# A change to a kernel

A Trainium2 kernel in raw Bass for eight cores. Each change is traced through the code before it is run; then its result is given, and at the end why.

## The inputs

From the reference program:

~~~python
D_MODEL = 1024
BATCH = 16
SEQ = 2048
DEPTH = 2
MEM_LEN = 256
N_MIXERS = 2
N_RET_LAYERS = (DEPTH + 1) // 2
N_CONV_LAYERS = DEPTH // 2
MIX_WIDTH = 2 * D_MODEL
XATTN_HEADS = 4
XATTN_WIDTH = MIX_WIDTH // 4
XATTN_HEAD_DIM = XATTN_WIDTH // XATTN_HEADS
BRANCH_WIDTH = MIX_WIDTH - XATTN_WIDTH
RET_HEADS = 8
RET_QK_DIM = D_MODEL // RET_HEADS
RET_V_DIM = BRANCH_WIDTH // RET_HEADS
CHUNK = 128
CONV_WIDTH = 31
ROPE_BASE = 10000.0
EPS = 1e-6
RET_IN_WIDTH = 2 * D_MODEL + BRANCH_WIDTH + XATTN_WIDTH + MIX_WIDTH
CONV_IN_WIDTH = 2 * BRANCH_WIDTH + XATTN_WIDTH + MIX_WIDTH
def setup_inputs(seed: int = 0) -> dict:
    key = jax.random.key(seed)
    ks = jax.random.split(key, 20)
    f32 = jnp.float32
    nrm = lambda k, shape, scale: jax.random.normal(k, shape, f32) * scale
    x = jax.random.normal(ks[0], (BATCH, SEQ, D_MODEL), f32)
    mem = jax.random.normal(ks[1], (BATCH, MEM_LEN, D_MODEL), f32)
    offset = jax.random.randint(ks[2], (BATCH, 1), 0, 1024, dtype=jnp.int32)
    positions = offset + jnp.arange(SEQ, dtype=jnp.int32)[None, :]
    return {
        "x": x,
        "mem": mem,
        "positions": positions,
        "mem_norm_g": 1.0 + nrm(ks[3], (D_MODEL,), 0.02),
        "w_mem_kv": nrm(ks[4], (D_MODEL, 2 * XATTN_WIDTH), D_MODEL ** -0.5),
        "norm_pre_g": 1.0 + nrm(ks[5], (DEPTH, D_MODEL), 0.02),
        "norm_post_g": 1.0 + nrm(ks[6], (DEPTH, D_MODEL), 0.02),
        "ret_w_in": nrm(ks[7], (N_RET_LAYERS, D_MODEL, RET_IN_WIDTH), D_MODEL ** -0.5),
        "ret_w_out": nrm(ks[8], (N_RET_LAYERS, MIX_WIDTH, D_MODEL), MIX_WIDTH ** -0.5),
        "conv_w_in": nrm(ks[9], (N_CONV_LAYERS, D_MODEL, CONV_IN_WIDTH), D_MODEL ** -0.5),
        "conv_dw_w": nrm(ks[10], (N_CONV_LAYERS, CONV_WIDTH, BRANCH_WIDTH), CONV_WIDTH ** -0.5),
        "conv_dw_b": nrm(ks[11], (N_CONV_LAYERS, BRANCH_WIDTH), 0.02),
        "conv_ln_g": 1.0 + nrm(ks[12], (N_CONV_LAYERS, BRANCH_WIDTH), 0.02),
        "conv_ln_b": nrm(ks[13], (N_CONV_LAYERS, BRANCH_WIDTH), 0.02),
        "conv_w_out": nrm(ks[14], (N_CONV_LAYERS, MIX_WIDTH, D_MODEL), MIX_WIDTH ** -0.5),
    }
~~~

## The kernel

This version passes the check below. Parts that the changes do not touch are left out, as marked.

~~~python
import math
import numpy as np
from contextlib import ExitStack
import concourse.bass as bass
import concourse.mybir as mybir
from concourse.bass_utils import run_bass_kernel_spmd
F32 = mybir.dt.float32
BF16 = mybir.dt.bfloat16
I32 = mybir.dt.int32
AF = mybir.ActivationFunctionType
ALU = mybir.AluOpType
AX = mybir.AxisListType
D = 1024
# ... lines 14 to 19 left out
NCH = 4
T = NCH * 128
RET_IN = 6144
CONV_IN = 5632
KB = 1024
# ... lines 25 to 33 left out
class Tally:
# ... lines 35 to 40 left out
    def up(self, name, key):
        self.total[name] = self.total.get(name, 0) + 1
        self.now[name, key] = self.total[name]
    def at(self, name, key):
        return 1 if self.known is None else self.known[name, key]
    def full(self, key):
        return (0, 1) if self.known is None else self.known_banks[key][:2]
    def empty(self, key):
        return (0, 1) if self.known is None else self.known_banks[key][2:]
# ... lines 50 to 77 left out
def emit(nc, N, nseq, seqlen):
    ngs = seqlen // T
    ng = nseq * ngs
# ... lines 81 to 83 left out
    def din(name, shape, dt=F32):
        return nc.dram_tensor(name, list(shape), dt, kind="ExternalInput").ap()
# ... lines 86 to 101 left out
    win_s = [nc.dram_tensor("win0_s", [12, 128, 8, 512], BF16).ap(),
             nc.dram_tensor("win1_s", [11, 128, 8, 512], BF16).ap()]
    wout_s = [nc.dram_tensor("wout0_s", [2, 128, 16, 512], BF16).ap(),
              nc.dram_tensor("wout1_s", [2, 128, 16, 512], BF16).ap()]
    glu_s = nc.dram_tensor("glu_s", [2, 12, 128, T + 32], BF16).ap()
    with ExitStack() as st:
        def sb(name, shape, dtype):
            return st.enter_context(nc.sbuf_tensor(name, list(shape), dtype))
        def sem(name):
            return st.enter_context(nc.semaphore(name))
# ... lines 112 to 140 left out
        ab = [a16((44 + i) * KB, T) for i in range(2)]
        R = [a16(40 * KB + 4 * RW * 2 * i, 4 * RW).rearrange("p (c w) -> p c w", c=4) for i in range(2)]
        Pb = [[a16((o + 2 * i) * KB, 4 * MEM).rearrange("p (h m) -> p h m", h=4) for i in range(2)] for o in (28, 49)]
        PT = [a16(o * KB, 8 * T).rearrange("p (x t) -> p x t", x=8) for o in (36, 32)]
        otmp = a32(37 * KB, D)
# ... lines 146 to 152 stand in the diff
                for i in range(n):
                    wo_off[L][first + i] = (at + i) * KB
        def Wo(L, nb, m):
            return a16(wo_off[L][16 * nb + m], 512)
        xqT = sb("xqT", [128, 4, T], BF16)
        oT = xqT
        yT = sb("yT", [128, 16, T], BF16)
# ... lines 160 to 185 left out
        def bank(i):
            return psum[:, i, :]
# ... lines 188 to 204 left out
        s_full = [sem(f"bank_full{b}") for b in range(8)]
# ... lines 206 to 213 left out
        for L in range(2):
            for b in range(12 - L):
                s_cast["in", L, b] = sem(f"win{L}_cast{b}")
            for b in range(2):
                s_cast["out", L, b] = sem(f"wout{L}_cast{b}")
# ... lines 219 to 224 stand in the diff
        s_ang = sem("rope_angle")
        s_sin = sem("rope_sin")
# ... lines 227 to 234 left out
        s_nm = sem("minus_mean")
        s_yt = sem("y_block")
        s_yl = sem("y_ln_block")
# ... lines 238 to 241 left out
        s_act = sem("ln_silu")
# ... lines 243 to 265 left out
        def last_tile(w):
# ... lines 267 to 269 left out
            if kind == "in0":
# ... lines 271 to 274 left out
                return ("xq", 0, g, 3) if b == 7 else ("gt", 0, g, 4 * (b - 8) + 3)
            if b < 6:
                return ("g", g, 2 * b + 1)
            return ("xq", 1, g, 3) if b == 6 else ("gt", 1, g, 4 * (b - 7) + 3)
        def full(key):
            b, n = N.full(key)
            return s_full[b], n
        def empty(key):
            b, n = N.empty(key)
# ... lines 284 to 292 stand in the diff
            @block.tensor
            def tensor_program(t):
# ... lines 295 to 298 left out
                def fill(key, b, pair=False):
                    banks = (b, b + 1) if pair else (b,)
                    for i in sorted({owed[x] for x in banks if x in owed}):
                        t.wait_ge(s_free[i[0]], i[1])
                    freed[b] += 1
                    for x in banks:
                        owed[x] = (b, freed[b])
                    filled[banks[-1]] += 1
                    N.banks[key] = (banks[-1], filled[banks[-1]], b, freed[b])
                def next_of_two():
                    ring[0] += 1
                    return ring[0] % 2
# ... lines 311 to 326 left out
                def norm_transposes(L, g, c):
                    b = 2 + c % 2
                    t.wait_ge(s_hb, N.at("hb", (L, g, c)))
                    fill(("tr", L, g, c), b)
                    transposes(b, hb[c % 2], 8).then_inc(s_full[b], 1)
                def queries_keys(g):
                    i = 0
                    for blk in range(4):
                        w = ("in0", g, blk)
# ... lines 336 to 342 stand in the diff
                                    c == 0, c == 3).then_inc(s_full[b], 1)
                def mem_queries0(g):
                    w = ("in0", g, 7)
                    for j in range(4):
                        fill(("xq", 0, g, j), j)
                        project(bank(j), w, lambda k: wk(w, k)[:, j * 128:(j + 1) * 128], lambda k: hT[:, k, :],
                                j == 0, j == 3).then_inc(s_full[j], 1)
                def mem_keys_values(s):
                    for mc in range(2):
                        t.wait_ge(s_hb, N.at("hb", ("mem", s, mc)))
                        fill(("tr", "mem", s, mc), 4 + mc)
                        transposes(4 + mc, hb[mc], 8).then_inc(s_full[4 + mc], 1)
                    for mc in range(2):
                        t.wait_ge(*empty(("tr", "mem", s, mc)))
                    w = ("kv", s, 0)
                    for h in range(4):
                        b = 6 + h % 2
                        fill(("kT", s, h), b)
                        project(bank(b)[:, 0:MEM], w, lambda k: wk(w, k)[:, h * 128:(h + 1) * 128],
                                lambda k: memT[:, k, :], h == 0, h == 3).then_inc(s_full[b], 1)
                    w2 = ("kv", s, 1)
                    for mc in range(2):
                        b = 4 + mc
                        fill(("v", s, mc), b)
                        project(bank(b), w2, lambda k: memT[:, k, mc * 128:(mc + 1) * 128], lambda k: wk(w2, k),
                                mc == 0, mc == 1).then_inc(s_full[b], 1)
                def value(g, i):
# ... lines 370 to 373 left out
                    project(bank(b), w, lambda k: hT[:, k, c * 128:(c + 1) * 128], lambda k: wk(w, k),
                            c == 0, c == 3).then_inc(s_full[b], 1)
                def scores(L, g, c, b0):
                    if c == 0:
                        for j in range(4):
                            t.wait_ge(*empty(("xq", L, g, j)))
                        if L == 0 and g % ngs == 0:
                            for h in range(4):
                                t.wait_ge(*empty(("kT", g // ngs, h)))
                    for i in range(2):
# ... lines 384 to 388 left out
                        ins.then_inc(s_full[b0 + i], 1)
                def prob_transposes(L, g, c, b):
                    t.wait_ge(s_prob, N.at("prob", (L, g, c)))
                    fill(("pt", L, g, c), b)
                    transposes(b, Pb[L][c % 2].rearrange("p h m -> p (h m)"), 8).then_inc(s_full[b], 1)
                def mem_out(L, g, h, b):
                    if h == 0:
                        for c in range(NCH):
                            t.wait_ge(*empty(("pt", L, g, c)))
                        if L == 0 and g % ngs == 0:
                            for mc in range(2):
                                t.wait_ge(*empty(("v", g // ngs, mc)))
                    fill(("mo", L, g, h), b)
                    for mc in range(2):
                        ins = t.matmul(bank(b), lhsT=memv[:, mc, h * 128:(h + 1) * 128], rhs=PT[L][:, 2 * h + mc, :],
                                       start=(mc == 0), stop=(mc == 1))
                    ins.then_inc(s_full[b], 1)
                def gate(L, g, m):
                    w = (f"in{L}", g, 8 - L + m // 4)
                    b = next_of_two() if L == 0 else (0, 1, 6, 7)[m % 4]
                    fill(("gt", L, g, m), b)
                    project(bank(b), w, lambda k: wk(w, k)[:, (m % 4) * 128:(m % 4) * 128 + 128], lambda k: hT[:, k, :],
                            m % 4 == 0, m % 4 == 3).then_inc(s_full[b], 1)
                def head(g, c):
                    t.wait_ge(s_qk, N.at("qk", (g, 1, c)))
                    fill(("qT", g, c), 2)
                    transposes(2, Qb[:, c, :], 8).then_inc(s_full[2], 1)
                    t.wait_ge(s_qk, N.at("qk", (g, 3, c)))
                    fill(("kTr", g, c), 3)
                    transposes(3, Kb[:, c, :], 8).then_inc(s_full[3], 1)
                def inner_scores(g, c):
                    t.wait_ge(*empty(("qT", g, c)))
                    t.wait_ge(*empty(("kTr", g, c)))
                    for hh in range(2):
# ... lines 423 to 428 left out
                        ins.then_inc(s_full[b], 1)
                def half(g, c, hh):
                    ST = STb[2 * (c % 2) + hh]
                    ob = 4 + 2 * hh
                    t.wait_ge(*empty(("sc", g, c, hh)))
                    if hh == 0:
                        t.wait_ge(*empty(("vv", g, 2, c)))
                    if c or g % ngs:
                        t.wait_ge(s_stbf, N.at("stbf", (g, c, hh)))
                    else:
                        t.wait_ge(s_fill, N.at("fill", ("stbf", g)))
# ... lines 440 to 446 left out
                    ins.then_inc(s_full[ob + 1], 1)
                    for pp in range(2):
                        b = 2 + pp
                        fill(("d", g, c, hh, pp), b)
# ... lines 451 to 453 left out
                                           rhs=Vb[:, c, h * DV:(h + 1) * DV], start=True, stop=True)
                        ins.then_inc(s_full[b], 1)
# ... lines 456 to 483 stand in the diff
                    for j in range(4):
                        b = (0, 1, 4, 5)[j]
                        if part == 0:
                            fill(("xq", 1, g, j), b)
                        ins = project(bank(b)[:, lo:lo + 256], w, lambda k: wk(w, k)[:, j * 128:(j + 1) * 128],
                                      lambda k: hT[:, k, lo:lo + 256], part == 0 and j == 0, part == 1 and j == 3)
                        if part == 1:
                            ins.then_inc(s_full[b], 1)
                def up_and_gate(g, cb, part=None):
# ... lines 493 to 495 left out
                    for kind, b, col in (("u", bu, (cb % 2) * 128), ("g", bg, 256 + (cb % 2) * 128)):
# ... lines 497 to 501 left out
                        if part != 0:
                            ins.then_inc(s_full[b], 1)
                def conv(g, cb):
                    t.wait_ge(s_rep[cb % 2], 64 * (6 * g + cb // 2 + 1))
                    if g == 0 and cb == 0:
                        t.wait_ge(s_fill, N.at("fill", "taps"))
# ... lines 508 to 512 left out
                    ins.then_inc(s_full[4], 1)
                def ln_sums(g, cb):
# ... lines 515 to 518 left out
                    t.matmul(bank(5), lhsT=ones[:], rhs=ybb[cb % 2], start=(cb == 0), stop=(cb == 11)
                             ).then_inc(s_full[5] if cb == 11 else s_lst, 1)
# ... lines 521 to 523 left out
                    t.matmul(bank(3), lhsT=ones[:], rhs=ysqb[cb % 2], start=(cb == 0), stop=(cb == 11)
                             ).then_inc(s_full[3] if cb == 11 else s_lst, 1)
                    if cb < 11:
                        N.up("lst", (g, cb, 1))
                def values_and_memory(g):
                    def ms(c):
# ... lines 530 to 541 left out
                    ms(2)
# ... lines 543 to 545 left out
                    ms(3)
                    value(g, 8)
                    value(g, 9)
                    pt(2)
# ... lines 550 to 578 stand in the diff
                    out_chunk(0, g, 1)
                    out_chunk(0, g, 2)
                    norm_transposes(1, g, 0)
                    out_chunk(0, g, 3, between=1)
                def layer1(g):
                    for part in range(2):
# ... lines 585 to 587 left out
                        t.wait_ge(*empty(("tr", 1, g, 2 * part)))
                        t.wait_ge(*empty(("tr", 1, g, 2 * part + 1)))
                        mem_queries1(g, part)
                        up_and_gate(g, 0, part)
                    for step in range(16):
# ... lines 593 to 599 stand in the diff
                            scores(1, g, step - 1, 0)
                        if step == 7:
                            mem_out(1, g, 0, 0)
                            mem_out(1, g, 1, 1)
                        if step == 8:
                            mem_out(1, g, 2, 0)
                            mem_out(1, g, 3, 1)
                        if 0 <= step - 3 < 12:
# ... lines 608 to 624 stand in the diff
                for g, s, first in groups:
                    layer0(g, s, first)
                    layer1(g)
            @block.vector
            def vector_program(v):
                def stat_wait(key):
                    v.wait_ge(s_stat, N.at("stat", key))
                def rope_angles(g):
# ... lines 633 to 643 left out
                    for which, shift, red in ((1, 0.0, red_s), (0, math.pi / 2, red_c)):
                        v.tensor_scalar(out=red, in0=ang, scalar1=shift, scalar2=1.0 / TWO_PI,
                                        op0=ALU.add, op1=ALU.mult).then_inc(s_ang, 1)
# ... lines 647 to 652 left out
                        v.tensor_scalar(out=red, in0=rt, scalar1=-MAGIC, scalar2=-TWO_PI,
                                        op0=ALU.add, op1=ALU.mult).then_inc(s_ang, 1)
# ... lines 655 to 664 left out
                def mean_square(out, in_, key):
                    v.wait_ge(s_sq, N.at("sq", key))
                    v.tensor_scalar(out=out, in0=in_, scalar1=1.0 / D, scalar2=EPS,
                                    op0=ALU.mult, op1=ALU.add).then_inc(s_ms, 1)
                def normed(L, g, c):
                    b = N.full(("tr", L, g, c))[0]
                    v.wait_ge(*full(("tr", L, g, c)))
                    v.tensor_tensor(out=hT[:, :, c * 128:(c + 1) * 128],
                                    in0=bank16(b).rearrange("p (k t) -> p k t", k=8),
                                    in1=gpre[:, L, :].unsqueeze(2).broadcast_to([128, 8, 128]), op=ALU.mult
                                    ).then_inc(s_free[b], 1)
# ... lines 676 to 736 left out
                def mem_out(L, g, h):
                    b = N.full(("mo", L, g, h))[0]
                    v.wait_ge(*full(("mo", L, g, h)))
                    v.tensor_copy(out=oT[:, h, :], in_=bank(b)).then_inc(s_free[b], 1)
                def mem_gate(L, g):
                    for h in range(4):
                        v.wait_ge(*empty(("mo", L, g, h)))
                        v.wait_ge(*empty(("gt", L, g, 12 + h)))
                        ins = v.tensor_tensor(out=yT[:, 12 + h, :], in0=oT[:, h, :], in1=yT[:, 12 + h, :], op=ALU.mult)
                    ins.then_inc(s_yt, 1)
                    N.up("yt", (L, g, "mem"))
                def head(g, c):
                    v.wait_ge(*full(("qT", g, c)))
                    v.tensor_tensor(out=qT[c % 2], in0=bank16(2).rearrange("p (h t) -> p h t", h=NH),
                                    in1=xi[:], op=ALU.mult).then_inc(s_free[2], 1)
                def decay_mask(g, c):
                    for hh in range(2):
                        b = 2 + hh
                        v.wait_ge(*full(("sc", g, c, hh)))
                        v.tensor_tensor(out=STb[2 * (c % 2) + hh], in0=bank(b).rearrange("p (h t) -> p h t", h=4),
                                        in1=mask[:, 4 * hh:4 * hh + 4, :], op=ALU.mult).then_inc(s_free[b], 1)
# ... lines 758 to 773 left out
                def new_state(g, c, hh):
                    for pp in range(2):
                        b = 2 + pp
                        v.wait_ge(*full(("d", g, c, hh, pp)))
                        if pp == 0 and (c or g % ngs):
                            v.wait_ge(s_stbf, N.at("stbf", (g, c, hh)))
                        for n in (2 * pp, 2 * pp + 1):
                            h = 4 * hh + n
                            ins = v.scalar_tensor_tensor(out=state[:, h, :], in0=state[:, h, :], scalar=cdec[h],
                                                         in1=o_part(b, n % 2), op0=ALU.mult, op1=ALU.add)
                        ins.then_inc(s_free[b], 1)
                def minus_mean(g, c, hh):
                    i = 2 * (c % 2) + hh
                    v.wait_ge(s_rstd, N.at("rstd", ("o", g, c, hh)))
                    v.scalar_tensor_tensor(out=r_nm[i], in0=r_mv[i][:, :, 0], scalar=-1.0, in1=r_rs[i],
                                           op0=ALU.mult, op1=ALU.mult).then_inc(s_nm, 1)
                    N.up("nm", (g, c, hh))
                def tail(g, c):
                    for p in range(2):
                        b = N.full(("ont", g, c, p))[0]
                        v.wait_ge(*full(("ont", g, c, p)))
                        v.wait_ge(*empty(("gt", 0, g, 6 * p + 5)))
                        v.tensor_tensor(out=yT[:, 6 * p:6 * p + 6, c * 128:(c + 1) * 128],
                                        in0=bank16(b)[:, 0:768].rearrange("p (m t) -> p m t", m=6),
# ... lines 798 to 804 stand in the diff
                    v.wait_ge(*full(("op", L, g, c)))
                    if c:
                        v.wait_ge(s_res, N.at("res", (L, g, c - 1)))
                    v.tensor_tensor(out=otmp, in0=psum[:, b0:b0 + 2, :].rearrange("p a b -> p (a b)"),
                                    in1=gpost[:, L, :], op=ALU.mult).then_inc(s_free[b0], 1)
                    v.wait_ge(*empty(("op", L, g, c)))
                    v.wait_ge(s_rstd, N.at("rstd", ("op", L, g, c)))
                    v.scalar_tensor_tensor(out=Xg[:, c, :], in0=otmp, scalar=o_rs[c], in1=Xg[:, c, :],
                                           op0=ALU.mult, op1=ALU.add).then_inc(s_res, 1)
                    N.up("res", (L, g, c))
# ... lines 815 to 817 left out
                def glu(g, cb):
                    v.wait_ge(*full(("u", g, cb)))
                    v.wait_ge(*empty(("g", g, cb)))
# ... lines 821 to 823 left out
                    v.scalar_tensor_tensor(out=glub[cb % 3][:], in0=sigb[cb % 2], scalar=1.0, in1=bank(b),
                                           op0=ALU.add, op1=ALU.mult).then_inc(s_free[b], 1)
                def layer0(g, s, first):
# ... lines 827 to 851 left out
                    maximum(0, g, 3)
                    normalise(0, g, 2)
# ... lines 854 to 874 stand in the diff
                    out_chunk(0, g, 0)
                    row_scale(1, g, 0)
                    tail(g, 3)
                    out_chunk(0, g, 1)
                    row_scale(1, g, 1)
                    normed(1, g, 0)
                    out_chunk(0, g, 2)
                    row_scale(1, g, 2)
                    normed(1, g, 1)
                    out_chunk(0, g, 3)
# ... lines 885 to 887 left out
                def ln_stats(g):
                    v.wait_ge(*empty(("lm", g)))
                    v.tensor_tensor(out=VAR, in0=MEAN, in1=MEAN, op=ALU.mult).then_inc(s_ln, 1)
# ... lines 891 to 893 left out
                    v.scalar_tensor_tensor(out=NMR, in0=bank(3), scalar=1.0 / BW, in1=VAR,
                                           op0=ALU.mult, op1=ALU.subtract).then_inc(s_free[3], 1)
                    v.wait_ge(*empty(("lq", g)))
# ... lines 897 to 900 left out
                    v.scalar_tensor_tensor(out=NMR, in0=MEAN, scalar=-1.0, in1=RSTD, op0=ALU.mult, op1=ALU.mult
# ... lines 902 to 904 left out
                def ln_apply(g, cb):
                    z = zb[cb % 2]
                    if cb >= 2:
                        v.wait_ge(s_act, N.at("act", (g, cb - 2)))
                    v.tensor_tensor(out=z, in0=convT[:, cb, :], in1=RSTD, op=ALU.mult).then_inc(s_z, 1)
                    N.up("z", (g, cb, 0))
# ... lines 911 to 916 stand in the diff
                            normalise(1, g, step - 2)
                        glu(g, step)
# ... lines 919 to 922 left out
                        if step in (7, 8):
                            mem_out(1, g, 2 * (step - 7))
                            mem_out(1, g, 2 * (step - 7) + 1)
                    if g + 1 < ng:
                        mean_square(n_rs[0], n_ss[0], (0, g + 1, NCH - 1))
                        N.up("ms", (0, g + 1))
# ... lines 929 to 943 stand in the diff
                mean_square(n_rs[0], n_ss[0], (0, 0, NCH - 1))
                N.up("ms", (0, 0))
                for c in range(NCH):
                    normed(0, 0, c)
                for g, s, first in groups:
                    layer0(g, s, first)
                    layer1(g)
            @block.scalar
            def scalar_program(a):
# ... lines 953 to 974 left out
                def normed_rows(L, g, c):
                    a.wait_ge(s_rstd, N.at("rstd", (L, g, c) if L else (L, g)))
                    if c >= 2:
                        a.wait_ge(*full(("tr", L, g, c - 2)))
                    elif L == 0 and g:
                        a.wait_ge(*full(("tr", 1, g - 1, c + 2)))
                    elif L == 1 and g % ngs == 0:
                        a.wait_ge(*full(("tr", "mem", g // ngs, c)))
                    elif L == 1:
                        a.wait_ge(*full(("tr", 0, g, c + 2)))
                    a.activation(out=hb[c % 2][:], in_=X[g % 2][:, c, :], func=AF.Copy, scale=n_rs[L][:, c:c + 1]
                                 ).then_inc(s_hb, 1)
                    N.up("hb", (L, g, c))
                def mem_rows(s):
# ... lines 989 to 991 left out
                    for mc in range(2):
                        a.wait_ge(s_rstd, N.at("rstd", ("mem", s, mc)))
# ... lines 994 to 996 left out
                def mem_values(s):
                    for mc in range(2):
                        b = N.full(("v", s, mc))[0]
                        a.wait_ge(*full(("v", s, mc)))
                        a.activation(out=memv[:, mc, :], in_=bank(b), func=AF.Copy).then_inc(s_free[b], 1)
                def mem_queries(L, g):
                    for j in range(4):
                        b = N.full(("xq", L, g, j))[0]
                        a.wait_ge(*full(("xq", L, g, j)))
                        if L == 1 and j == 0:
                            a.wait_ge(s_yt, N.at("yt", (0, g, "mem")))
                        elif j == 0 and g:
                            a.wait_ge(s_yt, N.at("yt", (1, g - 1, "mem")))
                        a.activation(out=xqT[:, j, :], in_=bank(b), func=AF.Copy).then_inc(s_free[b], 1)
# ... lines 1011 to 1029 left out
                def gate(L, g, m):
                    b = N.full(("gt", L, g, m))[0]
                    a.wait_ge(*full(("gt", L, g, m)))
                    a.activation(out=yT[:, m, :], in_=bank(b), func=AF.Silu).then_inc(s_free[b], 1)
                def head(g, c):
                    a.wait_ge(*full(("kTr", g, c)))
                    a.activation(out=kT[c % 2], in_=bank16(3).rearrange("p (h t) -> p h t", h=NH), func=AF.Copy
                                 ).then_inc(s_free[3], 1)
                def keep_state(g, c, hh):
                    for pp in range(2):
                        a.wait_ge(*empty(("d", g, c, hh, pp)))
# ... lines 1041 to 1044 left out
                def group_norm(g, c, hh):
                    i, ob = 2 * (c % 2) + hh, 4 + 2 * hh
                    a.wait_ge(s_nm, N.at("nm", (g, c, hh)))
                    for n in range(4):
                        h = 4 * hh + n
                        ins = a.activation(out=ONb[c][:, h * DV:(h + 1) * DV], in_=o_part(ob, n), func=AF.Identity,
# ... lines 1051 to 1057 stand in the diff
                    if first:
                        mem_rows(s)
                    mem_queries(0, g)
                    if first:
# ... lines 1062 to 1080 left out
                    head(g, 0)
                    for c in range(NCH):
                        gate(0, g, 4 * c)
                        if c == 0 and g + 1 < ng:
                            rope_sines(g + 1)
                        keep_state(g, c, 0)
                        gate(0, g, 4 * c + 1)
# ... lines 1088 to 1096 stand in the diff
                        row_squares(1, g, c)
                        normed_rows(1, g, c)
                def layer1(g):
                    mem_queries(1, g)
                    for step in range(15):
                        if step < 12:
                            cb = step
                            a.wait_ge(*full(("g", g, cb)))
                            if cb >= 2:
                                a.wait_ge(*empty(("u", g, cb - 2)))
# ... lines 1107 to 1113 stand in the diff
                            a.activation(out=convT[:, cb, :], in_=bank(4), func=AF.Identity, bias=dwb[:, cb:cb + 1]
                                         ).then_inc(s_free[4], 1)
                            a.wait_ge(*empty(("cv", g, cb)))
# ... lines 1117 to 1125 left out
                            exps(1, g, step - 1)
                        if 7 <= step < 11 and g + 1 < ng:
# ... lines 1128 to 1145 stand in the diff
                            a.wait_ge(s_yl, N.at("yl", (g, cb - 2)))
# ... lines 1147 to 1157 stand in the diff
                for c in range(NCH):
                    row_squares(0, 0, c)
                for c in range(NCH):
                    normed_rows(0, 0, c)
                for g, s, first in groups:
                    layer0(g, s, first)
                    layer1(g)
            @block.gpsimd
            def pool_program(p):
# ... lines 1167 to 1177 left out
                def casts(i, j):
                    for kind, L, b in units[i:j]:
                        done = s_cast[kind, L, b]
                        if kind == "in" and L == 1 and b < 6:
                            for half_, col in ((0, 256 * b), (1, BW + 256 * b)):
                                p.dma_start(out=win_s[1][b][:, :, 256 * half_:256 * half_ + 256],
                                            in_=w_in_d[1].rearrange("(k p) n -> p k n", p=128)[:, :, col:col + 256]
                                            ).then_inc(done, 16)
                            continue
                        dst, src = {"kv": (wkv_s, wkv_d), "in": (win_s[L], w_in_d[L]), "out": (wout_s[L], w_out_d[L])}[kind]
                        p.dma_start(out=dst[b], in_=src.rearrange("(k p) n -> p k n", p=128)[:, :, b * 512:b * 512 + 512]
                                    ).then_inc(done, 16)
                def power(x, n, key):
                    p.wait_ge(s_ms, N.at("ms", key))
                    p.tensor_tensor(out=x, in0=x, in1=mhalf[:, 0:n], op=ALU.pow).then_inc(s_rstd, 1)
                    N.up("rstd", key)
                def rotated(g, blk):
                    dst = Qb if blk < 2 else Kb
                    for c in range(NCH):
                        p.wait_ge(*empty(("qk", g, blk, c)))
# ... lines 1198 to 1200 left out
                def layer0(g, s, first):
# ... lines 1202 to 1208 left out
                    if first:
# ... lines 1210 to 1212 left out
                        N.up("fill", ("stbf", g))
                        p.wait_ge(s_fill, N.at("fill", ("stbf", g)))
# ... lines 1215 to 1220 left out
                        power(o_rs[c], 1, ("op", 0, g, c))
                        power(n_rs[1][:, c:c + 1], 1, (1, g, c))
# ... lines 1223 to 1234 stand in the diff
                p.wait_ge(s_taps, 32)
                p.tensor_tensor(out=WD[:].rearrange("p b q c i -> p (b q c) i"),
                                in0=dws.unsqueeze(2).broadcast_to([128, 12 * 32, 32]),
                                in1=eye32.unsqueeze(1).broadcast_to([128, 12 * 32, 32]), op=ALU.mult
                                ).then_inc(s_fill, 1)
                N.up("fill", "taps")
                p.wait_ge(s_fill, N.at("fill", "taps"))
                power(n_rs[0], 4, (0, 0))
                for g, s, first in groups:
                    layer0(g, s, first)
                    layer1(g)
            @block.sync
            def sync_program(q):
# ... lines 1248 to 1270 left out
                def wo_load(L, g, i):
                    first, n, at = WO_AT[L][i]
                    while n:
                        nb, m = first // 16, first % 16
# ... lines 1275 to 1282 stand in the diff
                        q.wait_ge(s_xs[c], 16 * (g - 1))
                    q.dma_start(out=X[g % 2][:, c, :], in_=x_d[g * T + c * 128:g * T + (c + 1) * 128, :]
# ... lines 1285 to 1291 left out
                def glu_out(g, cb):
                    q.wait_ge(*empty(("u", g, cb)))
# ... lines 1294 to 1314 left out
                q.wait_ge(s_fill, N.at("fill", "zero"))
# ... lines 1316 to 1321 left out
                for g, s, first in groups:
# ... lines 1323 to 1339 left out
                    for i in range(2, 7):
                        wo_load(0, g, i)
                    w_until(("in1", g, 6))
                    w_until(("in1", g, 0))
                    for step in range(13):
                        if step % 2 == 1:
                            w_until(("in1", g, step // 2 + 1) if step < 11 else ("in1", g, 7))
                        if step < 12:
                            glu_out(g, step)
# ... lines 1349 to 1362 stand in the diff
                        q.wait_ge(s_res, N.at("res", (1, g, c)))
                        q.dma_start(out=out_d[g * T + c * 128:g * T + (c + 1) * 128, :], in_=X[g % 2][:, c, :]
                                    ).then_inc(s_xs[c], 16)
                for c in range(NCH):
                    q.wait_ge(s_xs[c], 16 * ng)
# ... lines 1368 to 1376 left out
def _core_inputs(i, nseq, inputs, consts):
    sl = slice(i * nseq, (i + 1) * nseq)
    x = np.ascontiguousarray(inputs["x"][sl]).reshape(-1, D)
    mem = np.ascontiguousarray(inputs["mem"][sl]).reshape(-1, D)
# ... lines 1381 to 1400 left out
def run(inputs, n_cores, nseq, seqlen):
# ... lines 1402 to 1405 left out
    consts, _ = make_consts()
# ... lines 1407 to 1411 left out
def kernel(x, mem, positions, mem_norm_g, w_mem_kv, norm_pre_g, norm_post_g, ret_w_in, ret_w_out,
# ... lines 1413 to 1417 left out
    out, _ = run(inputs, 8, 2, 2048)
    return out.astype(np.float32)
~~~

## The check

Each version is built for the chip and then run in the instruction-level simulator with its race detector on. The run must end, and the outputs must be finite and agree with the reference within bounds. A version can fail by a data race, a semaphore race, a deadlock, NaN or inf, wrong values, a read of memory that it has not written, or a refusal by the build. The simulator fills memory that was never written with NaN and refuses most reads of bytes that still belong to an earlier tile.

## Change 1, to the kernel above

~~~diff
--- before.py
+++ after.py
@@ -146,7 +146,7 @@
         dws = a32(54 * KB, 12 * 32)
         eye32 = a32(54 * KB + 1536, 32)
         WO_AT = [[(0, 4, 46), (4, 8, 0), (12, 6, 8), (18, 9, 16), (27, 2, 28), (29, 2, 32), (31, 1, 36)],
-                 [(0, 10, 46), (10, 8, 24), (18, 14, 0)]]
+                 [(12, 4, 46), (28, 4, 50), (0, 1, 54), (16, 1, 55), (1, 4, 24), (17, 4, 28), (5, 7, 0), (21, 7, 7)]]
         wo_off = [{}, {}]
         for L in range(2):
             for first, n, at in WO_AT[L]:
@@ -219,6 +219,7 @@
         s_ws = [sem(f"ws_in{i}") for i in range(NWS)]
         s_wfree = sem("ws_piece_used")
         s_wo = [sem(f"wo_in{i}") for i in range(2)]
+        s_wo1 = [sem(f"wo1_in{i}") for i in range(3)]
         s_x = [sem(f"x_in{i}") for i in range(NCH)]
         s_xs = [sem(f"x_out{i}") for i in range(NCH)]
         s_mem = [sem(f"mem_in{i}") for i in range(2)]
@@ -284,9 +285,9 @@
             return s_free[b], n
         def glu_count(g, cb):
             return 32 * ((12 * g + cb) // 3 + 1)
-        def wo_count(L, g, nb):
-            runs = [sum(1 for first, n, _ in WO_AT[l] if first < 16 * nb + 16 and first + n > 16 * nb) for l in range(2)]
-            return 16 * (g * (runs[0] + runs[1]) + runs[0] + L * runs[1])
+        def wo_count(g, nb):
+            runs = sum(1 for first, n, _ in WO_AT[0] if first < 16 * nb + 16 and first + n > 16 * nb)
+            return 16 * runs * (g + 1)
         n_const = 7 * 16
         groups = [(g, g // ngs, g % ngs == 0) for g in range(ng)]
         with nc.Block() as block:
@@ -336,7 +337,7 @@
                         for c in range(NCH):
                             if blk == 0:
                                 t.wait_ge(*empty(("tr", 0, g, c)))
-                            b = i % 8
+                            b = (i + 4) % 8
                             i += 1
                             fill(("qk", g, blk, c), b)
                             project(bank(b), w, lambda k: hT[:, k, c * 128:(c + 1) * 128], lambda k: wk(w, k),
@@ -456,28 +457,44 @@
                 def tail(g, c):
                     for p in range(2):
                         t.wait_ge(*empty(("o", g, c, p)))
-                        b = next_of_two()
+                        b = next_of_two() if c == 2 else 2 + p
                         fill(("ont", g, c, p), b)
                         transposes(b, ONb[c][:, 768 * p:768 * p + 768], 6).then_inc(s_full[b], 1)
                 def out_chunk(L, g, c, between=None):
                     b0 = 4 + 2 * (c % 2)
-                    if c == 0 and L == 1:
-                        t.wait_ge(s_yl, N.at("yl", (g, 11)))
                     if c == 0:
                         t.wait_ge(s_yt, N.at("yt", (L, g, "mem")))
-                    if L == 0:
-                        for p in range(2):
-                            t.wait_ge(*empty(("ont", g, c, p)))
+                    for p in range(2):
+                        t.wait_ge(*empty(("ont", g, c, p)))
                     fill(("op", L, g, c), b0, pair=True)
                     for nb in range(2):
                         if c == 0:
-                            t.wait_ge(s_wo[nb], wo_count(L, g, nb))
+                            t.wait_ge(s_wo[nb], wo_count(g, nb))
                         for m in range(16):
                             ins = t.matmul(bank(b0 + nb), lhsT=yT[:, m, c * 128:(c + 1) * 128], rhs=Wo(L, nb, m),
                                            start=(m == 0), stop=(m == 15))
                         if nb == 0 and between is not None:
                             norm_transposes(1, g, between)
                     ins.then_inc(s_full[b0 + 1], 1)
+                def out_rows(g, cs, ms):
+                    for c in cs:
+                        b0 = (4, 6, 0, 2)[c]
+                        if ms[0] == 12:
+                            fill(("op", 1, g, c), b0, pair=True)
+                    for m in ms:
+                        if m < 12:
+                            t.wait_ge(s_yl, N.at("yl", (g, m)))
+                        if m == 1:
+                            t.wait_ge(s_wo1[1], 32 * (g + 1))
+                        if m == 5:
+                            t.wait_ge(s_wo1[2], 32 * (g + 1))
+                        for c in cs:
+                            b0 = (4, 6, 0, 2)[c]
+                            for nb in range(2):
+                                ins = t.matmul(bank(b0 + nb), lhsT=yT[:, m, c * 128:(c + 1) * 128], rhs=Wo(1, nb, m),
+                                               start=(m == 12), stop=(m == 11))
+                            if m == 11:
+                                ins.then_inc(s_full[b0 + 1], 1)
                 def mem_queries1(g, part):
                     w = ("in1", g, 6)
                     lo = 256 * part
@@ -550,29 +567,28 @@
                     value(g, 10)
                     value(g, 11)
                     pt(3)
+                    head(g, 0)
                     for h in range(4):
-                        mem_out(0, g, h, 2 + h)
+                        mem_out(0, g, h, 4 + h)
                 def layer0(g, s, first):
                     queries_keys(g)
                     mem_queries0(g)
                     if first:
                         mem_keys_values(s)
                     values_and_memory(g)
-                    head(g, 0)
                     for c in range(NCH):
                         inner_scores(g, c)
                         gate(0, g, 4 * c)
                         half(g, c, 0)
                         gate(0, g, 4 * c + 1)
-                        if c == 3:
-                            tail(g, 0)
                         half(g, c, 1)
                         gate(0, g, 4 * c + 2)
                         if c < 3:
                             head(g, c + 1)
                         else:
-                            tail(g, 1)
+                            tail(g, 0)
                         gate(0, g, 4 * c + 3)
+                    tail(g, 1)
                     tail(g, 2)
                     out_chunk(0, g, 0)
                     tail(g, 3)
@@ -593,7 +609,9 @@
                         if 1 <= step < 12:
                             up_and_gate(g, step)
                         if step >= 12:
-                            gate(1, g, step - 12)
+                            gate(1, g, 2 * (step - 12))
+                        if 12 <= step < 15:
+                            gate(1, g, 2 * (step - 12) + 1)
                         if 3 <= step < 7:
                             prob_transposes(1, g, step - 3, 2)
                         if 1 <= step < 5:
@@ -608,17 +626,22 @@
                             conv(g, step - 3)
                         if 0 <= step - 4 < 12:
                             ln_sums(g, step - 4)
-                    for m in range(4, 16):
+                    for m in range(7, 16):
                         gate(1, g, m)
                     if g + 1 < ng:
                         norm_transposes(0, g + 1, 0)
                         norm_transposes(0, g + 1, 1)
-                    out_chunk(1, g, 0)
+                    t.wait_ge(s_yt, N.at("yt", (1, g, "mem")))
+                    t.wait_ge(s_wo1[0], 64 * (g + 1))
+                    out_rows(g, (0, 1), (12, 13, 14, 15))
                     if g + 1 < ng:
                         norm_transposes(0, g + 1, 2)
                         norm_transposes(0, g + 1, 3)
-                    for c in range(1, NCH):
-                        out_chunk(1, g, c)
+                    out_rows(g, (2,), (12, 13, 14, 15))
+                    out_rows(g, (3,), (12, 13, 14, 15))
+                    out_rows(g, (0, 1, 2, 3), range(8))
+                    for c in range(NCH):
+                        out_rows(g, (c,), (8, 9, 10, 11))
                 t.wait_ge(s_ident, 32)
                 for c in range(NCH):
                     norm_transposes(0, 0, c)
@@ -798,7 +821,7 @@
                                         in1=yT[:, 6 * p:6 * p + 6, c * 128:(c + 1) * 128], op=ALU.mult
                                         ).then_inc(s_free[b], 1)
                 def out_chunk(L, g, c):
-                    b0 = 4 + 2 * (c % 2)
+                    b0 = 4 + 2 * (c % 2) if L == 0 else (4, 6, 0, 2)[c]
                     Xg = X[g % 2]
                     mean_square(o_rs[c], o_ss[c], ("op", L, g, c))
                     N.up("ms", ("op", L, g, c))
@@ -854,21 +877,21 @@
                     prob_in(0, g, 2)
                     normalise(0, g, 3)
                     prob_in(0, g, 3)
+                    head(g, 0)
                     for h in range(4):
                         mem_out(0, g, h)
-                    head(g, 0)
                     for c in range(NCH):
                         decay_mask(g, c)
+                        new_state(g, c, 0)
                         group_stats(g, c, 0)
-                        new_state(g, c, 0)
                         minus_mean(g, c, 0)
-                        if c == 3:
-                            tail(g, 0)
+                        new_state(g, c, 1)
                         group_stats(g, c, 1)
-                        new_state(g, c, 1)
-                        minus_mean(g, c, 1)
                         if c < 3:
                             head(g, c + 1)
+                        else:
+                            tail(g, 0)
+                        minus_mean(g, c, 1)
                     tail(g, 1)
                     mem_gate(0, g)
                     tail(g, 2)
@@ -911,6 +934,12 @@
                     v.wait_ge(s_z, N.at("z", (g, cb, 0)))
                     v.tensor_tensor(out=z, in0=z, in1=NMR, op=ALU.add).then_inc(s_z, 1)
                     N.up("z", (g, cb, 1))
+                def ln_gate(g, cb):
+                    v.wait_ge(s_act, N.at("act", (g, cb)))
+                    v.wait_ge(*empty(("gt", 1, g, cb)))
+                    v.tensor_tensor(out=yT[:, cb, :], in0=ab[cb % 2], in1=yT[:, cb, :], op=ALU.mult
+                                    ).then_inc(s_yl, 1)
+                    N.up("yl", (g, cb))
                 def layer1(g):
                     for step in range(12):
                         if 2 <= step < 6:
@@ -929,15 +958,15 @@
                     ln_stats(g)
                     for cb in range(12):
                         ln_apply(g, cb)
-                    mem_gate(1, g)
-                    if g + 1 < ng:
-                        normed(0, g + 1, 0)
-                        normed(0, g + 1, 1)
-                    out_chunk(1, g, 0)
-                    if g + 1 < ng:
-                        normed(0, g + 1, 2)
-                        normed(0, g + 1, 3)
-                    for c in range(1, NCH):
+                        if cb >= 1:
+                            ln_gate(g, cb - 1)
+                        if cb == 4:
+                            mem_gate(1, g)
+                        if g + 1 < ng and cb in (5, 7):
+                            normed(0, g + 1, cb - 5)
+                            normed(0, g + 1, cb - 4)
+                    ln_gate(g, 11)
+                    for c in range(NCH):
                         out_chunk(1, g, c)
                 v.wait_ge(s_early, 64)
                 rope_angles(0)
@@ -1051,7 +1080,7 @@
                                            scale=r_rs[i][:, n:n + 1], bias=r_nm[i][:, n:n + 1])
                     ins.then_inc(s_free[ob], 1)
                 def out_squares(L, g, c):
-                    b0 = 4 + 2 * (c % 2)
+                    b0 = 4 + 2 * (c % 2) if L == 0 else (4, 6, 0, 2)[c]
                     a.wait_ge(*full(("op", L, g, c)))
                     square(junk[:], psum[:, b0:b0 + 2, :].rearrange("p a b -> p (a b)"), o_ss[c], ("op", L, g, c))
                 def layer0(g, s, first):
@@ -1088,9 +1117,9 @@
                         group_norm(g, c, 0)
                         keep_state(g, c, 1)
                         gate(0, g, 4 * c + 2)
-                        group_norm(g, c, 1)
                         if c < 3:
                             head(g, c + 1)
+                        group_norm(g, c, 1)
                         gate(0, g, 4 * c + 3)
                     for c in range(NCH):
                         out_squares(0, g, c)
@@ -1107,7 +1136,8 @@
                             b = N.full(("g", g, cb))[0]
                             a.activation(out=sigb[cb % 2], in_=bank(b), func=AF.Tanh, scale=0.5).then_inc(s_free[b], 1)
                         else:
-                            gate(1, g, step - 12)
+                            gate(1, g, 2 * (step - 12))
+                            gate(1, g, 2 * (step - 12) + 1)
                         if step >= 3:
                             cb = step - 3
                             a.wait_ge(*full(("cv", g, cb)))
@@ -1128,18 +1158,18 @@
                             row_squares(0, g + 1, step - 7)
                         if step in (12, 13) and g + 1 < ng:
                             normed_rows(0, g + 1, step - 12)
-                    gate(1, g, 3)
+                    gate(1, g, 6)
                     a.wait_ge(*full(("lm", g)))
                     a.activation(out=MEAN, in_=bank(5), func=AF.Copy, scale=1.0 / BW).then_inc(s_free[5], 1)
-                    gate(1, g, 4)
+                    gate(1, g, 7)
                     a.wait_ge(s_ln, N.at("ln", (g, 1)))
                     a.activation(out=RSTD, in_=VAR, func=AF.Ln).then_inc(s_std, 1)
                     N.up("std", (g, 0))
                     a.wait_ge(s_std, N.at("std", (g, 0)))
                     a.activation(out=RSTD, in_=RSTD, func=AF.Exp, scale=-0.5).then_inc(s_std, 1)
                     N.up("std", (g, 1))
-                    gate(1, g, 5)
-                    gate(1, g, 6)
+                    gate(1, g, 8)
+                    gate(1, g, 9)
                     for cb in range(12):
                         a.wait_ge(s_z, N.at("z", (g, cb, 1)))
                         if cb >= 2:
@@ -1147,11 +1177,10 @@
                         a.activation(out=ab[cb % 2], in_=zb[cb % 2], func=AF.Silu, scale=lng[:, cb:cb + 1],
                                      bias=lnb[:, cb:cb + 1]).then_inc(s_act, 1)
                         N.up("act", (g, cb))
-                        if cb < 9:
-                            gate(1, g, 7 + cb)
-                    if g + 1 < ng:
-                        normed_rows(0, g + 1, 2)
-                        normed_rows(0, g + 1, 3)
+                        if cb < 6:
+                            gate(1, g, 10 + cb)
+                        if g + 1 < ng and cb in (6, 7):
+                            normed_rows(0, g + 1, cb - 4)
                     for c in range(NCH):
                         out_squares(1, g, c)
                 rope_sines(0)
@@ -1223,12 +1252,6 @@
                 def layer1(g):
                     if g + 1 < ng:
                         power(n_rs[0], 4, (0, g + 1))
-                    for cb in range(12):
-                        p.wait_ge(s_act, N.at("act", (g, cb)))
-                        p.wait_ge(*empty(("gt", 1, g, cb)))
-                        p.tensor_tensor(out=yT[:, cb, :], in0=ab[cb % 2], in1=yT[:, cb, :], op=ALU.mult
-                                        ).then_inc(s_yl, 1)
-                        N.up("yl", (g, cb))
                     for c in range(NCH):
                         power(o_rs[c], 1, ("op", 1, g, c))
                 casts(0, 6)
@@ -1275,8 +1298,9 @@
                         k = min(n, 16 - m)
                         if g == 0:
                             q.wait_ge(s_cast["out", L, nb], 16)
+                        done = s_wo[nb] if L == 0 else s_wo1[(0, 0, 0, 0, 1, 1, 2, 2)[i]]
                         q.dma_start(out=a16(at * KB, k * 512).rearrange("p (m n) -> p m n", m=k),
-                                    in_=wout_s[L][nb][:, m:m + k, :]).then_inc(s_wo[nb], 16)
+                                    in_=wout_s[L][nb][:, m:m + k, :]).then_inc(done, 16)
                         first, n, at = first + k, n - k, at + k
                 def x_load(g, c):
                     if g >= 2:
@@ -1349,14 +1373,17 @@
                         if step >= 1:
                             copies(g, step - 1)
                     q.wait_ge(*full(("cv", g, 11)))
-                    wo_load(1, g, 0)
+                    for i in range(4):
+                        wo_load(1, g, i)
                     w_until(("in1", g, 8))
                     q.wait_ge(*full(("lm", g)))
                     q.wait_ge(*full(("lq", g)))
-                    wo_load(1, g, 1)
+                    wo_load(1, g, 4)
+                    wo_load(1, g, 5)
                     w_until(("in1", g, 9))
                     q.wait_ge(s_z, N.at("z", (g, 6, 0)))
-                    wo_load(1, g, 2)
+                    wo_load(1, g, 6)
+                    wo_load(1, g, 7)
                     w_until(("in1", g, 10))
                     w_until(("in0", g + 1, 0))
                     for c in range(NCH):
~~~

### Trace

1. The hunks in order.
 - `WO_AT[1]`: three runs become eight, at 46-55, 24-31 and 0-13 KB.
 - `s_wo1`: three new semaphores.
 - `wo_count(g, nb)`: counts layer 0 only.
 - `queries_keys`: starts at bank 4.
 - PE `tail`: banks 2/3 except for c = 2. PE `out_chunk` becomes layer 0 only, and `out_rows` is new, on bank pairs 4, 6, 0, 2.
 - PE `values_and_memory`/`layer0`: `head(g, 0)` goes before `mem_out`, which moves to banks 4-7; the tails move later.
 - PE `layer1`: gates 0-6 are issued in steps 12-15, 7-15 after, then `out_rows`.
 - Vector: `out_chunk` banks, layer 0 order, new `ln_gate`, and `mem_gate` and `normed` moved into the `ln_apply` loop.
 - Scalar: `out_squares` banks, `head` before `group_norm(c,1)`, gates earlier in layer 1, `normed_rows` inside the LN loop.
 - Pool: the LN product is removed from `layer1`.
 - Sync: `s_wo1` increments and eight `wo_load(1, ...)` calls.

2. Output weights. The runs cover rows 12-15, 28-31, 0, 16, 1-4, 17-20, 5-11 and 21-27, which is all 32, in the same three byte ranges as before. None crosses a multiple of 16, so each is one DMA. Index 0 of `s_wo1` receives 4 x 16 = 64 per group, and the others 32. The waits are `64 * (g + 1)` and `32 * (g + 1)`. In `out_rows`, m = 0 is in the first set, m = 1..4 in the second and m = 5..11 in the third. Each wait is for the full total, as the Trainium skill's DMA page requires. Layer 0: nb 0 meets three runs and nb 1 meets five (run (12,6) is split), so the counts 48 and 80 per group agree with the DMAs. This closes.

3. Banks of `out_rows`. `fill(("op", 1, g, c), b0, pair=True)` records s_full[b0+1] and s_free[b0]. The last matmul does `ins.then_inc(s_full[b0 + 1], 1)`, and the vector frees `s_free[b0]` with the same tuple. Scalar squares read the same pair first, because the vector's `mean_square` waits for `s_sq`. Scalar and vector therefore do not meet in the bank. Each accumulation starts at m = 12 and stops at m = 11 in its own pair. This closes.

4. Layer 0 order. Can `head` before `group_norm(c,1)` on scalar form a cycle? Scalar `head(c+1)` needs PE `head(c+1)`, which needs bank 3 freed by `new_state(c,1)`. The vector runs that before `group_stats(c,1)`, and its inputs come from PE `half(c,1)`, issued earlier. `minus_mean(c,1)` follows vector `head(c+1)`, and `group_norm(c,1)` follows that. No edge leads back. For c = 3, `tail(0)` needs gates 5 and 11, both earlier. PE `tail(2)` needs gate 15, which follows `group_norm(3,1)`, and that needs only vector `tail(0)`. This closes.

5. `head(g, 0)` before `mem_out`: where `qT` and `kT` lie is left out, so an alias with `PT[0]` (36-44 KB) cannot be excluded or shown. Nothing is concluded from it.

6. Layer 1 gates by weight tile. `w = (f"in{L}", g, 8 - L + m // 4)` puts gates 4-7 in tile 8 and 12-15 in tile 10. PE step 14 issues `gate(1, g, 4)` and only then `conv(g, 11)`. Sync does `q.wait_ge(*full(("cv", g, 11)))` before `w_until(("in1", g, 8))`. Does tile 8 arrive in time? If `w_until` loads no further than its argument, PE waits for tile 8 and sync waits for conv 11 for ever. The body of `w_until` is left out, so this is a probable cycle, not a proved one.

7. Tile 10 likewise: sync waits `s_z, N.at("z", (g, 6, 0))` before `w_until(("in1", g, 10))`. `ln_apply(6)` needs act 4. Scalar issues gates 12 and 13 before act 4 (`gate(1, g, 10 + cb)` at cb = 2, 3). This is a second cycle under the same condition.

8. The LN loop on scalar and vector, by hand.
 Scalar runs gates 8 and 9, then for each cb does `a.wait_ge(s_z, N.at("z", (g, cb, 1)))`, the Silu, and `if cb < 6: gate(1, g, 10 + cb)`. Trip 0 runs gate 10, trip 1 gate 11, trip 4 gate 14 and trip 5 gate 15. Gate 15 therefore comes after the wait for z(5, 1).
 Vector: trip 0 runs `ln_apply(0)`; trip 1 runs `ln_apply(1)` and `ln_gate(0)`; trip 4 runs `ln_apply(4)` and `ln_gate(3)`, then, by `if cb == 4`, `mem_gate(1, g)`.
 `mem_gate` loops h = 0..3 over `v.wait_ge(*empty(("gt", L, g, 12 + h)))`, so at h = 3 it waits for gate 15 to be emptied.

9. Can another increment meet that wait? Gate 15 uses bank `(0, 1, 6, 7)[3]` = 7. `empty` returns s_free[7] with the exact count for that fill, and the increment comes from scalar's `a.activation(out=yT[:, m, :] ...).then_inc(s_free[b], 1)` for m = 15. Earlier fills of bank 7 give lower counts, and later ones come after it. Nothing else meets it.

10. Can scalar reach gate 15 with the vector stopped in `mem_gate`? It needs z(5, 1), whose only increment is the second `tensor_tensor` of `ln_apply(g, 5)`. That is vector trip 5, after trip 4's `mem_gate`. The Trainium skill's PSUM page gives the vector and scalar queues as strict FIFO, so no later instruction passes the wait. Vector waits for gate 15; scalar waits for z(5, 1). The cycle closes within printed lines and depends on no timing.

11. The remaining places. `ln_gate(cb-1)` needs act and gate cb-1, both earlier on scalar. It writes `yT` in place and `s_yl` counts in the order PE reads. Removing pool's product takes away its waits on `s_act` and `gt`, and `ln_gate` repeats both. The `normed` pairs at cb = 5 and 7 lie beyond the stop.

12. Weighing. The `mem_gate` cycle of steps 8-10 is certain on every schedule in the first group. The weight cycle of step 6 would come earlier if `w_until` does not run ahead. Both are the same kind: the run stops in layer 1 of group 0 with vector and scalar, or PE and sync, waiting on each other. The forecast is a deadlock.

Verdict before the run: it deadlocks (chance of passing: 2 in 100).

### Result

The version deadlocked.

~~~text
DeadlockException: Deadlock detected!
simulate(): machine quiescent with 5 timeline(s) still parked — deadlock:
  Core 0: DVE waits for ACT, ACT waits for DVE.
  Core 0: DVE is stuck at I-19476 (EventSemaphore, just before kernel.py:768): bank_free7 (Sem115) is 22 and must be >= 23. ACT I-25049 (Activation, kernel.py:1062) would add 1, but comes 4 instructions after I-25045, where ACT is stuck; 149 more instructions would add to it.
  Core 0: ACT is stuck at I-25045 (EventSemaphore, just before kernel.py:1177): z_step (Sem191) is 11 and must be >= 13. DVE I-19479 (TensorTensor, kernel.py:932) would add 1, but comes 3 instructions after I-19476, where DVE is stuck; 188 more instructions would add to it.
  Core 0: PE is stuck at I-2309 (EventSemaphore, just after kernel.py:325): y_block (Sem186) is 1 and must be >= 2. DVE I-19477 (TensorTensor, kernel.py:768) would add 1, but comes 1 instruction after I-19476, where DVE is stuck; 14 more instructions would add to it.
  Core 0: SP is stuck at I-29540 (EventSemaphore, just before kernel.py:1302): z_step (Sem191) is 11 and must be >= 14. DVE I-19479 (TensorTensor, kernel.py:932) would add 1, but comes 3 instructions after I-19476, where DVE is stuck; 188 more instructions would add to it.
  Core 0: PL is stuck at I-28622 (EventSemaphore, just before kernel.py:1221): mean_square (Sem179) is 20 and must be >= 21. DVE I-19539 (TensorScalarPtr, kernel.py:690) would add 1, but comes 63 instructions after I-19476, where DVE is stuck; 151 more instructions would add to it.
~~~

## Trying a fix

Steps 8 to 10 found this: DVE waits in `mem_gate` for `bank_free7` 23, gate 15's release, while ACT, before Silu 5, waits for `z_step` 13, which `ln_apply(g, 5)` supplies. `mem_gate` must follow that call; trip 6 does, still before trip 7's `normed`.

~~~diff
--- before.py
+++ after.py
@@ -961,5 +961,5 @@
                         if cb >= 1:
                             ln_gate(g, cb - 1)
-                        if cb == 4:
+                        if cb == 6:
                             mem_gate(1, g)
                         if g + 1 < ng and cb in (5, 7):
~~~

By trip 6 the vector has supplied z(5, 1) and yl(3), so scalar reaches gate 15. PE already stands at the `y_block` wait, past all its gates, so the weight cycles of steps 6 and 7 did not bite. PE then passes that wait and issues the transposes that trip 7's `normed` needs. The counts are unchanged. The main risk is a race hidden until now, such as in group 1. Chance of passing: 80 in 100.

The patched version passed the check.

The run confirms that the cycle is gone and that no race or wrong value showed behind it; the patched version was not run on a chip. The patch cures the fault. It gives up `mem_gate` in trip 4, so the first `normed` pair now comes before it. By the printed lines trip 5, after `ln_apply(g, 5)`, would also do, but no run tested that place. No other printed place needs mending.

## Why change 1 failed

The rule that decides the case is queue order: the Trainium skill's PSUM page gives the vector and scalar queues as strict FIFO, so neither can pass its wait. Before the change `mem_gate(1, g)` stood after the whole `ln_apply` loop, so every `z` count that scalar needed on its way to gate 15 had its increment issued first.

A chip would hang too, since the waits are real semaphore waits on in-order queues; no chip run is shown.

The trace in hindsight. The forecast of a deadlock was right, by the real cause, and steps 8 to 10 decided it. Recounts of step 2 agree: 32 weight rows, 64/32/32 for `s_wo1`, 48 and 80 for layer 0.

Steps 6 and 7 rested on the left-out body of `w_until` and said so. The result settles them: PE stands at `y_block`, past gates 4 to 15, while SP is still before `w_until(("in1", g, 10))`. Sync asks for tile 8 only after conv 11, which PE issues after gate 4. Tiles 8 and 10 had therefore arrived ahead, likely because `w_until` loads further than its argument, and the probable cycle of step 6 and the second one of step 7 do not exist. The patched version keeps that order and ran to the end.

Step 5 left open whether `qT` or `kT` shares bytes with `PT[0]`. The patched version leaves those lines alone, and the check reported nothing there.

To carry over. When a multi-wait helper is moved inside a loop that alternates with another engine's loop, find for each of its waits the instruction of the other loop that satisfies it, and check that neither this instruction nor anything before it in its queue needs, directly or through a third engine, what the moving engine issues after that wait.
